# A change to a kernel

A Trainium2 kernel in Tile. Each change is traced through the code before it is run; then its result is given, and at the end why.

## The inputs

From the reference program:

~~~python
D_MODEL = 2048
BATCH = 1
SEQ = 256
DEPTH = 2
N_A_LAYERS = DEPTH // 2
N_B_LAYERS = DEPTH - N_A_LAYERS
CONV_WIDTH = 31
N_HEADS = 16
HEAD_DIM = D_MODEL // N_HEADS
D_FF = -(-(8 * D_MODEL) // (3 * 256)) * 256
BRANCHES = ((128, 1), (512, 4), (2048, 16))
BLOCK = 128
RMS_EPS = 1e-6
LN_EPS = 1e-5
kernel_name = "yoco_conformer_dilated_alibi"
_drawn_inputs = setup_inputs
def setup_inputs(seed: int = 0) -> dict:
    key = jax.random.key(seed)
    ks = jax.random.split(key, 24)
    D, F, W = D_MODEL, D_FF, CONV_WIDTH
    def dense(k, shape, fan_in):
        return jax.random.normal(k, shape, jnp.float32) * (fan_in ** -0.5)
    def gain(k, shape):
        return 1.0 + 0.02 * jax.random.normal(k, shape, jnp.float32)
    def bias(k, shape):
        return 0.02 * jax.random.normal(k, shape, jnp.float32)
    return {
        "x": jax.random.normal(ks[0], (BATCH, SEQ, D), jnp.float32),
        "a_norm_g": gain(ks[1], (N_A_LAYERS, D)),
        "conv_w1": dense(ks[2], (N_A_LAYERS, D, 2 * D), D),
        "conv_b1": bias(ks[3], (N_A_LAYERS, 2 * D)),
        "conv_dw": dense(ks[4], (N_A_LAYERS, W, D), W),
        "conv_dw_b": bias(ks[5], (N_A_LAYERS, D)),
        "conv_ln_g": gain(ks[6], (N_A_LAYERS, D)),
        "conv_ln_b": bias(ks[7], (N_A_LAYERS, D)),
        "conv_w2": dense(ks[8], (N_A_LAYERS, D, D), D),
        "conv_b2": bias(ks[9], (N_A_LAYERS, D)),
        "kv_norm_g": gain(ks[10], (D,)),
        "w_k": dense(ks[11], (D, D), D),
        "w_v": dense(ks[12], (D, D), D),
        "b_norm_g": gain(ks[13], (N_B_LAYERS, D)),
        "w_q": dense(ks[14], (N_B_LAYERS, D, D), D),
        "w_o": dense(ks[15], (N_B_LAYERS, D, D), D),
        "ffn_norm_g": gain(ks[16], (DEPTH, D)),
        "ffn_w_gate": dense(ks[17], (DEPTH, D, F), D),
        "ffn_w_up": dense(ks[18], (DEPTH, D, F), D),
        "ffn_w_down": dense(ks[19], (DEPTH, F, D), F),
        "final_norm_g": gain(ks[20], (D,)),
    }
def setup_inputs(seed=0):
    import zlib
    import numpy as np
    out = dict(_drawn_inputs(seed))
    spreads = {}
    factors = {'a_norm_g': 3.868,
     'conv_b1': 3.753,
     'conv_ln_g': 3.528,
     'conv_ln_b': 4.124,
     'kv_norm_g': 7.289,
     'b_norm_g': 8.0,
     'ffn_norm_g': 3.105,
     'final_norm_g': 2.864}
    for name, (base, spread) in spreads.items():
        noise = np.random.default_rng([zlib.crc32(name.encode()), seed]).standard_normal(out[name].shape)
        drawn = base * np.exp(spread * noise) if base else spread * noise
        out[name] = __import__('jax').numpy.asarray(drawn.astype(out[name].dtype))
    for name, factor in factors.items():
        out[name] = (out[name] * factor).astype(out[name].dtype)
    return out
~~~

## The kernel

This version passes the check below.

~~~python
from contextlib import ExitStack, nullcontext
import numpy as np
import concourse.bass as bass
import concourse.tile as tile
from concourse import mybir
from concourse._compat import with_exitstack
F32 = mybir.dt.float32
F32R = mybir.dt.float32r
AF = mybir.ActivationFunctionType
ALU = mybir.AluOpType
AX = mybir.AxisListType
PSUM = bass.MemoryType.PSUM
P = 128
D = 2048
S = 256
DT = D // P
F = 5632
FT = F // P
NH = 16
TAPS = 31
PAD = TAPS - 1
RMS_EPS = 1e-6
LN_EPS = 1e-5
SCALE = P ** -0.5
SLOPES = [2.0 ** (-8.0 * (h + 1) / NH) for h in range(NH)]
BRANCHES = ((128, 1), (512, 4), (2048, 16))
GK, NB = 4, 256
GKV, NBV = 2, 512
RAW, AHEAD = 4, 2
NATIVE = 4
TAPS_OF = [(6, 0)] * 14 + [(6, 0), (3, 16)]
_VEC = {}
_NV = 0
for _n, _w in (("a_g", DT), ("b1", 2 * DT), ("dw", DT * TAPS), ("dw_b", DT), ("ln_g", DT), ("ln_b", DT),
               ("b2", DT), ("kv_g", DT), ("b_g", DT), ("f0_g", DT), ("f1_g", DT), ("eps", 2)):
    _VEC[_n] = _NV
    _NV += _w
C_ONES, C_ID, C_DIST, C_CNT = 0, P, 2 * P, 5 * P
_NC = 8 * P
def _constants():
    c = np.zeros((P, _NC), np.float32)
    c[:, C_ONES:C_ONES + P] = 1.0 / D
    c[:, C_ID:C_ID + P] = np.eye(P, dtype=np.float32)
    p = np.arange(P)[:, None]
    k = np.arange(P)[None, :]
    for i, (qo, ko) in enumerate(((0, 0), (P, 0), (P, P))):
        dist = (p + qo) - (k + ko)
        cnt = np.zeros((P, P), np.float32)
        for window, dil in BRANCHES:
            cnt += (dist >= 0) & (dist % dil == 0) & (dist <= window)
        c[:, C_DIST + i * P:C_DIST + (i + 1) * P] = np.where(cnt > 0, dist, 1e30)
        c[:, C_CNT + i * P:C_CNT + (i + 1) * P] = cnt
    return c
FIRST, LINE = 16512, 512
def _up(n, k):
    return -(-n // k) * k
def _bc(ap, n):
    return ap.unsqueeze(1).broadcast_to([ap.shape[0], n, ap.shape[1]])
@with_exitstack
def trunk(ctx: ExitStack, tc: tile.TileContext, xT, vec, const, w1, w2, wk, wv, wq, wo, wg0, wu0, wd0, wg1, wu1, wd1, fing, out):
    nc = tc.nc
    fp = ctx.enter_context(tc.tile_pool(name="fp", bufs=1))
    vecs = fp.tile([P, _NV], F32, name="vecs")
    small = {n: [fp.tile([P, 8], F32, name=f"{n}{i}") for i in range(k)] for n, k in (("table", 2), ("rstdn", 1), ("den", 3), ("m", 2), ("ss", 2))}
    turn = dict.fromkeys(small, 0)
    used_b = _up(4 * _NV, 32) + 32 * sum(map(len, small.values()))
    fp.tile([P, (_up(FIRST + used_b, LINE) - FIRST - used_b) // 4], F32, name="fill")
    def little(name, n):
        i = turn[name]
        turn[name] = (i + 1) % len(small[name])
        return small[name][i][:, 0:n]
    cp = ctx.enter_context(tc.tile_pool(name="cp", bufs=1))
    rp = ctx.enter_context(tc.tile_pool(name="rp", bufs=1))
    wp = ctx.enter_context(tc.tile_pool(name="wp", bufs=1))
    sp = ctx.enter_context(tc.tile_pool(name="sp", bufs=2))
    cst = cp.tile([P, _NC], F32, name="cst")
    nc.scalar.dma_start(vecs[:, 0:3 * DT], vec[:, 0:3 * DT])
    ones = cst[:, C_ONES:C_ONES + P]
    ident = cst[:, C_ID:C_ID + P]
    rms_eps, ln_eps = (vecs[:, _VEC["eps"] + i:_VEC["eps"] + i + 1] for i in range(2))
    distm = cst[:, C_DIST:C_DIST + 3 * P]
    cnt = cst[:, C_CNT:C_CNT + 3 * P]
    def v(name, i, n=1):
        o = _VEC[name] + i
        return vecs[:, o:o + n]
    hT = rp.tile([P, DT, S], F32, name="hT")
    def new_x(pool, name, n=DT):
        return pool.tile([P, n, 2, S], F32R, name=name)
    blocks = []
    def plan(w, u, kt_n, gk=GK):
        blocks.extend((w, u, g, gk) for g in range(kt_n // gk))
    for u in range(DT):
        plan(w1, u, DT)
    for g in range(DT // GK):
        blocks.extend((w2, u, g, GK) for u in range(2))
    for u in range(2, DT // 2):
        plan(w2, u, DT)
    for wg, wu, wd in ((wg0, wu0, wd0), (wg1, wu1, wd1)):
        for u in range(FT // 2):
            plan(wg, u, DT)
            plan(wu, u, DT)
        if wd is wd1:
            for c in range(D // NBV):
                plan(wd, c, FT, GKV)
        else:
            for u in range(DT // 2):
                plan(wd, u, FT)
            for c in range(D // NBV):
                plan(wv, c, DT, GKV)
            for w in (wk, wq, wo):
                for u in range(DT // 2):
                    plan(w, u, DT)
    ready = []
    used = [0]
    conv_pool = []
    def emit_block():
        i = len(ready)
        w, u, g, gk = blocks[i]
        shape = [P, gk, GK * NB // gk]
        native = NATIVE if g == 0 and (w is w1 or w is w2 and u < 2) else 0
        if native:
            raw = conv_pool[0].tile(shape, F32, name="rawn", bufs=2)
        else:
            raw = wp.tile(shape, F32, name="raw", bufs=RAW)
        hi = lo = None
        if native < gk:
            hi = wp.tile(shape, F32R, name="whi", bufs=AHEAD + 1)
            lo = wp.tile(shape, F32R, name="wlo", bufs=AHEAD + 1)
        src = w[u, g].rearrange("p (k n) -> p k n", k=gk)
        step = gk if i >= DT // GK else 1 if i == 0 else 2
        for s in range(0, gk, step):
            if i < DT // GK:
                load_x(GK * g + s, step)
            part = slice(s, s + step)
            nc.sync.dma_start(raw[:, part, :], src[:, part, :])
            part = slice(max(s, native), s + step)
            if part.start < part.stop:
                nc.scalar.copy(hi[:, part, :], raw[:, part, :])
                eng = nc.gpsimd if (w is w1 and i >= 6) or (w is w2 and u < 2 and (u, g) in ((0, 1), (1, 1), (0, 2))) else nc.vector
                eng.tensor_tensor(out=lo[:, part, :], in0=raw[:, part, :], in1=hi[:, part, :].bitcast(F32), op=ALU.subtract)
        ready.append((raw, hi, lo))
        if i == DT // GK - 1:
            x_loaded()
    def next_block(w, u, g, ahead=AHEAD):
        i = used[0]
        used[0] += 1
        assert blocks[i][:3] == (w, u, g)
        while len(ready) < min(len(blocks), i + 1 + ahead):
            emit_block()
        return ready[i]
    queue = []
    def later(n, fn):
        queue.append([n, fn])
    def tick():
        for e in queue:
            e[0] -= 1
        for e in [e for e in queue if e[0] < 0]:
            queue.remove(e)
            e[1]()
    def flush():
        while queue:
            tick()
    one = ctx.enter_context(tc.tile_pool(name="one", bufs=1, space=PSUM))
    psum = []
    narrow_first = [False]
    def block(bk, x, hi, lo, tiles, kt_n):
        def wide():
            for kt, j, m, ws in tiles:
                nc.tensor.matmul(bk[:, m, :, :], hi[:, j, ws], x[:, kt, :, :], start=kt == 0, stop=kt == kt_n - 1 and m_last,
                                 skip_group_check=True)
        def narrow():
            for kt, j, m, ws in tiles:
                nc.tensor.matmul(bk[:, m, 0, :], lo[:, j, ws], x[:, kt, 0, :], start=False, stop=kt == kt_n - 1 and not m_last,
                                 skip_group_check=True)
        m_last = narrow_first[0] and tiles[0][0] > 0
        for fn in (narrow, wide) if m_last else (wide, narrow):
            fn()
        narrow_first[0] = not m_last
    def bank2():
        return psum[-1].tile([P, 2, 2, S], F32, name="pp", bufs=2)
    def aux(shape):
        return psum[-1].tile(shape, F32, name="aux", bufs=3 if len(psum) > 1 else 5)
    def project(w, u, kt_n, x, xf=None):
        bk = psum[-1].tile([P, 2, S], F32, name="pp", bufs=2) if xf is not None else bank2()
        for g in range(kt_n // GK):
            raw, hi, lo = next_block(w, u, g)
            tiles = [(g * GK + j, j, m, slice(m * P, (m + 1) * P)) for j in range(GK) for m in range(2)]
            if xf is not None:
                for kt, j, m, ws in tiles:
                    first, last = kt == 0, kt == kt_n - 1
                    if kt < NATIVE:
                        passes = ((raw, xf[:, j, :]),)
                    else:
                        passes = ((hi, x[:, kt, 0, :]), (hi, x[:, kt, 1, :]), (lo, x[:, kt, 0, :]))
                    for i, (a, b) in enumerate(passes):
                        nc.tensor.matmul(bk[:, m, :], a[:, j, ws], b, start=first and m == 0 and i == 0,
                                         stop=last and i == len(passes) - 1, skip_group_check=True)
            else:
                block(bk, x, hi, lo, tiles, kt_n)
            tick()
        return bk
    def project_pair(w, xf, x, bks):
        parts = [next_block(w, u, 0, 0)[0] for u in range(2)]
        for s in range(0, GK, 2):
            for bk, raw in zip(bks, parts):
                for kt in (s, s + 1):
                    for m in range(2):
                        nc.tensor.matmul(bk[:, m, 0, :], raw[:, kt, m * P:(m + 1) * P], xf[:, kt, :], start=kt == 0, stop=False,
                                         skip_group_check=True)
            yield
        for g in range(1, DT // GK):
            for u, bk in enumerate(bks):
                hi, lo = next_block(w, u, g, 0)[1:]
                tiles = [(g * GK + j, j, m, slice(m * P, (m + 1) * P)) for j in range(GK) for m in range(2)]
                for wide in ((True, False), (False, True))[u]:
                    for kt, j, m, ws in tiles:
                        if not wide:
                            nc.tensor.matmul(bk[:, m, 0, :], lo[:, j, ws], x[:, kt, 0, :], start=False, stop=False, skip_group_check=True)
                        else:
                            nc.tensor.matmul(bk[:, m, :, :], hi[:, j, ws], x[:, kt, :, :], start=False, stop=kt == DT - 1,
                                             skip_group_check=True)
                yield
    def project_nat(w, c, x, kt_n=DT, done=None):
        n = kt_n // GKV
        held = AHEAD + 1 if done else 0
        if done:
            outs = [aux([P, NBV]) for _ in range(2)]
        else:
            bk = bank2()
            outs = [bk[:, t, :, :].rearrange("p a b -> p (a b)") for t in range(2)]
        def tiles(hi, lo, g, j, t):
            kt = g * GKV + j
            o = outs[t]
            ts = slice(t * P, (t + 1) * P)
            nc.tensor.matmul(o, x[:, kt, 0, ts], hi[:, j, :], start=kt == 0, stop=False)
            nc.tensor.matmul(o, x[:, kt, 0, ts], lo[:, j, :], start=False, stop=False)
            nc.tensor.matmul(o, x[:, kt, 1, ts], hi[:, j, :], start=False, stop=kt == kt_n - 1)
        for g in range(n - held):
            hi, lo = next_block(w, c, g)[1:]
            for j in range(GKV):
                for t in range(2):
                    tiles(hi, lo, g, j, t)
            tick()
        last = []
        for t in range(2) if done else ():
            for g in range(n - held, n):
                if t == 0:
                    last.append(next_block(w, c, g)[1:])
                for j in range(GKV):
                    tiles(*last[g - n + held], g, j, t)
            done(t, outs[t])
        return outs
    def collect(bk, pool, name, bufs):
        t = pool.tile([P, 2, S], F32, name=name, bufs=bufs)
        nc.scalar.copy(t, bk[:, :, 1, :])
        nc.vector.tensor_tensor(out=t, in0=bk[:, :, 0, :], in1=t, op=ALU.add)
        return t
    def split_scaled(x, i, g):
        nc.scalar.activation(x[:, i, 0, :], hT[:, i, :], AF.Identity, scale=g)
        nc.vector.scalar_tensor_tensor(out=x[:, i, 1, :], in0=hT[:, i, :], scalar=g, in1=x[:, i, 0, :].bitcast(F32),
                                       op0=ALU.mult, op1=ALU.subtract)
    def table(func, ins):
        with tc.issue_after(ins):
            nc.scalar.activation(little("table", 1), ones[:, 0:1], func)
    class Norm:
        def __init__(self):
            self.acc = sp.tile([P, 2, S], F32, name="sqacc", bufs=2)
            self.n = 0
        def add(self, pair, square=nc.scalar, add=nc.gpsimd):
            sq = sp.tile([P, 2, S], F32, name="sq") if self.n else self.acc
            if square is nc.scalar:
                nc.scalar.activation(sq, pair, AF.Square)
            else:
                square.tensor_tensor(out=sq, in0=pair, in1=pair, op=ALU.mult)
            if self.n:
                add.tensor_tensor(out=self.acc, in0=self.acc, in1=sq, op=ALU.add)
            self.n += 1
        def rstd(self):
            st = aux([P, S])
            for i in range(2):
                nc.tensor.matmul(st, ones, self.acc[:, i, :], start=i == 0, stop=i == 1)
            r = sp.tile([P, S], F32, name="rstd")
            nc.scalar.activation(r, st, AF.Sqrt, bias=rms_eps)
            nc.vector.reciprocal(r, r)
            self.r = r
        def rstd_nat(self):
            st = aux([P, 2])
            for t in range(2):
                for i in range(2):
                    nc.tensor.matmul(st[:, t:t + 1], self.acc[:, i, t * P:(t + 1) * P], ones[:, 0:1], start=i == 0, stop=i == 1)
            r = little("rstdn", 2)
            nc.scalar.activation(r, st, AF.Sqrt, bias=rms_eps)
            nc.vector.reciprocal(r, r)
            self.rn = r
    def residual(bk, u, bias, norm):
        h2 = hT[:, 2 * u:2 * u + 2, :]
        if bias is None:
            nc.vector.tensor_tensor(out=h2, in0=bk[:, :, 0, :], in1=h2, op=ALU.add)
        else:
            for i in range(2):
                nc.vector.scalar_tensor_tensor(out=h2[:, i, :], in0=bk[:, i, 0, :], scalar=v(bias, 2 * u + i), in1=h2[:, i, :],
                                               op0=ALU.add, op1=ALU.add)
        nc.vector.tensor_tensor(out=h2, in0=bk[:, :, 1, :], in1=h2, op=ALU.add)
        norm.add(h2)
    def out_proj(w, kt_n, x, bias, g, first=()):
        nx = new_x(rp, "x")
        norm = Norm()
        for u in range(DT // 2):
            residual(first[u] if u < len(first) else project(w, u, kt_n, x), u, bias, norm)
            for i in (2 * u, 2 * u + 1):
                split_scaled(nx, i, v(g, i))
        return nx, norm
    x = new_x(rp, "x")
    norm = Norm()
    with tc.tile_pool(name="cv", bufs=1) as cv, tc.tile_pool(name="cvu", bufs=1) as cvu:
        conv_psum = ExitStack()
        psum.append(conv_psum.enter_context(tc.tile_pool(name="psc", bufs=1, space=PSUM)))
        conv_pool.append(cv)
        cT = cv.tile([P, DT, S], F32, name="cT")
        xf = cv.tile([P, NATIVE, S], F32, name="xf")
        diag = cv.tile([P, TAPS_OF[-1][1], P], F32, name="diag", tag="z")
        up = cvu.tile([P, DT, PAD + S], F32, name="up")
        nc.gpsimd.memset(up[:, :, 0:PAD], 0.0)
        warm = little("table", 1)
        nc.scalar.activation(warm, up[:, 0, 0:1], AF.Identity)
        def load_x(kt, n):
            nc.sync.dma_start(hT[:, kt:kt + n, :], xT[:, kt:kt + n, :])
            for j in range(kt, kt + n):
                if j < NATIVE:
                    nc.vector.tensor_scalar(out=xf[:, j, :], in0=hT[:, j, :], scalar1=v("a_g", j), scalar2=None, op0=ALU.mult)
                else:
                    split_scaled(x, j, v("a_g", j))
        def x_loaded():
            nc.sync.dma_start(cst, const)
            nc.sync.dma_start(vecs[:, 3 * DT:], vec[:, 3 * DT:])
            for j in range(0, DT, 2):
                norm.add(hT[:, j:j + 2, :], *((nc.gpsimd, nc.gpsimd) if j < DT // 2 else (nc.scalar, nc.vector)))
        shift = None
        def glu(bk, j):
            nc.vector.tensor_tensor(out=bk, in0=bk, in1=_bc(norm.r, 2), op=ALU.mult)
            gate = cv.tile([P, S], F32, name="gate", bufs=2)
            sigmoid = nc.scalar.activation(gate, bk[:, 0, :], AF.Sigmoid, bias=v("b1", DT + j))
            nc.vector.scalar_tensor_tensor(out=up[:, j, PAD:], in0=bk[:, 1, :], scalar=v("b1", j), in1=gate, op0=ALU.add, op1=ALU.mult)
            return sigmoid.ins
        n_diag = TAPS_OF[-1][1]
        def set_diag(k):
            nc.scalar.activation(diag[:, k, :], ident, AF.Copy, scale=v("dw", (DT - 1) * TAPS + k))
        def conv(j):
            n_pool, n_pe = TAPS_OF[j]
            n_vec = TAPS - n_pool - n_pe
            acc = [aux([P, S]) for _ in range(3 if n_pe else 2)]
            parts = []
            leaves = 0
            def tap(k):
                return up[:, j, k:k + S], v("dw", j * TAPS + k)
            def on_pe():
                for k in range(n_pe):
                    nc.tensor.matmul(acc[2], diag[:, k, :], tap(k)[0], start=k == 0, stop=k == n_pe - 1)
            def on_vector(k, i):
                win, w = tap(k)
                if i < 2:
                    nc.scalar.activation(acc[i], win, AF.Copy, scale=w)
                else:
                    nc.vector.scalar_tensor_tensor(out=acc[i % 2], in0=win, scalar=w, in1=acc[i % 2], op0=ALU.mult, op1=ALU.add)
            def products(lo, hi):
                for k in range(lo, hi):
                    if k % 4 == 0:
                        parts.append(cv.tile([P, 4, S], F32, name="prod", bufs=3))
                    dst = parts[-1][:, k % 4, :]
                    if k == n_pool:
                        nc.scalar.activation(dst, shift, AF.Copy, scale=-1.0)
                    else:
                        win, w = tap(TAPS - n_pool + k)
                        if k == 0:
                            i = nc.scalar.activation(dst, win, AF.Identity, scale=w, bias=v("dw_b", j))
                        else:
                            i = nc.scalar.activation(dst, win, AF.Copy, scale=w)
                        last_product[:] = [i.ins]
            def step(n):
                if n == 0:
                    nonlocal leaves
                    leaves = n_pool + (shift is not None)
                if n == 0 and n_pe:
                    on_pe()
                vector = [i for i in range(n_vec) if i * 4 // n_vec == n]
                if n_pe:
                    for i in vector:
                        on_vector(n_pe + i, i)
                if n < 2:
                    products(*((0, 4) if n == 0 else (4, leaves)))
                if not n_pe:
                    for i in vector:
                        on_vector(n_pe + i, i)
                a = parts[0]
                if n == 2:
                    for q in range(4, leaves, 4):
                        m = min(4, leaves - q)
                        nc.gpsimd.tensor_tensor(out=a[:, 0:m, :], in0=a[:, 0:m, :], in1=parts[q // 4][:, 0:m, :], op=ALU.add)
                    for m in (2, 1):
                        nc.gpsimd.tensor_tensor(out=a[:, 0:m, :], in0=a[:, 0:m, :], in1=a[:, m:2 * m, :], op=ALU.add)
                if n == 3:
                    for i, b in enumerate(acc):
                        nc.vector.tensor_tensor(out=cT[:, j, :], in0=b, in1=cT[:, j, :] if i else a[:, 0, :], op=ALU.add)
            return step
        def set_shift():
            nonlocal shift
            st = aux([P, S])
            nc.tensor.matmul(st, ones, cT[:, 0, :], start=True, stop=True)
            shift = cv.tile([P, S], F32, name="shift")
            nc.scalar.activation(shift, st, AF.Copy, scale=float(DT))
        last_product = []
        st = one.tile([P, 2, S], F32, name="st", tag="one")
        left = []
        sqa = []
        def stats(j):
            if j in (0, DT - 3, DT - 2, DT - 1):
                sq = cv.tile([P, S], F32, name=f"sq{j}", bufs=1)
                nc.scalar.activation(sq, cT[:, j, :], AF.Square)
                if j == 0:
                    sqa.append(sq)
            else:
                sq = cv.tile([P, S], F32, name="sq", bufs=2)
                nc.scalar.activation(sq, cT[:, j, :], AF.Square)
                nc.gpsimd.tensor_tensor(out=sqa[0], in0=sqa[0], in1=sq, op=ALU.add)
            nc.tensor.matmul(st[:, 0, :], ones, cT[:, j, :], start=j == 0, stop=j == DT - 1, skip_group_check=True)
            if j == DT - 3:
                nc.tensor.matmul(st[:, 1, :], ones, sqa[0], start=False, stop=False, skip_group_check=True)
            if j >= DT - 3:
                nc.tensor.matmul(st[:, 1, :], ones, sq, start=False, stop=j == DT - 1, skip_group_check=True)
        for j in range(DT):
            bk = project(w1, j, DT, x, xf)
            if j == 0:
                norm.rstd()
                later(6, set_shift)
                later(8, lambda: nc.gpsimd.tensor_tensor(out=cT[:, 0:2, :], in0=cT[:, 0:2, :], in1=_bc(shift, 2), op=ALU.subtract))
            with tc.high_priority():
                sigmoid = glu(bk, j)
            step = conv(j)
            for n in range(4):
                later(n, lambda step=step, n=n: step(n))
            if 4 <= j < 13:
                with tc.issue_after(sigmoid):
                    for k in range((j - 4) * n_diag // 9, (j - 3) * n_diag // 9):
                        set_diag(k)
            if j < DT - 3:
                later(12, lambda j=j: stats(j))
            else:
                left.append(j)
        flush()
        table(AF.Sqrt, last_product[-1])
        for _ in range(3):
            emit_block()
        for j in left:
            stats(j)
        conv_psum.close()
        psum.append(ctx.enter_context(tc.tile_pool(name="ps", bufs=1, space=PSUM)))
        z = cv.tile([P, DT, 2, S], F32R, name="z", tag="z")
        bks = [bank2(), bank2()]
        pair = project_pair(w2, cT, z, bks)
        with tc.manual_schedule(engines={mybir.EngineType.Activation, mybir.EngineType.DVE, mybir.EngineType.Pool}):
            mu = cv.tile([P, S], F32, name="mu")
            rl = sp.tile([P, S], F32, name="rstd")
            groups = [(0, 1), (1, 1)] + [(j, 2) for j in range(2, DT, 2)]
            def centred(j, n, eng, m):
                c2 = cT[:, j:j + n, :]
                eng.tensor_tensor(out=c2, in0=c2, in1=_bc(m, n), op=ALU.subtract)
            def scaled(j, n):
                c2 = cT[:, j:j + n, :]
                nc.vector.tensor_tensor(out=c2, in0=c2, in1=_bc(st[:, 1, :], n), op=ALU.mult)
                for q in range(j, j + n):
                    nc.scalar.activation(cT[:, q, :], cT[:, q, :], AF.Silu, bias=v("ln_b", q), scale=v("ln_g", q))
            def parted(j, n):
                nc.vector.tensor_copy(z[:, j:j + n, 0, :], cT[:, j:j + n, :])
                nc.vector.tensor_tensor(out=z[:, j:j + n, 1, :], in0=cT[:, j:j + n, :], in1=z[:, j:j + n, 0, :].bitcast(F32), op=ALU.subtract)
            nc.scalar.activation(rl, st[:, 0, :], AF.Square)
            nc.scalar.copy(mu, st[:, 0, :])
            centred(*groups[0], nc.vector, st[:, 0, :])
            nc.vector.tensor_tensor(out=rl, in0=st[:, 1, :], in1=rl, op=ALU.subtract)
            nc.scalar.activation(rl, rl, AF.Sqrt, bias=ln_eps)
            centred(*groups[1], nc.vector, st[:, 0, :])
            for j, n in groups[5:]:
                centred(j, n, nc.gpsimd, mu)
            nc.vector.reciprocal(st[:, 1, :], rl)
            for i, (j, n) in enumerate(groups):
                if 2 <= i < 5:
                    centred(j, n, nc.vector, st[:, 0, :])
                scaled(j, n)
                if j in (1, 2):
                    next(pair)
                if j >= 8:
                    parted(j - 4, 2)
                if j == 10:
                    next(pair)
                    next(pair)
            emit_block()
            parted(12, 2)
            next(pair)
            parted(14, 2)
            next(pair)
            emit_block()
            emit_block()
            next(pair)
            next(pair)
            parted(0, 2)
            parted(2, 2)
        x, norm = out_proj(w2, DT, z, "b2", "f0_g", bks)
    silu = []
    def ffn_hidden(ff, wg, wu, x, norm):
        hid = new_x(ff, "hid", FT)
        for u in range(FT // 2):
            if u == 0:
                later(1, norm.rstd)
            bg = project(wg, u, DT, x)
            t = collect(bg, ff, "t", 4)
            nc.gpsimd.tensor_tensor(out=t, in0=t, in1=_bc(norm.r, 2), op=ALU.mult)
            silu.append(nc.scalar.activation(t, t, AF.Silu).ins)
            nc.gpsimd.tensor_tensor(out=t, in0=t, in1=_bc(norm.r, 2), op=ALU.mult)
            o = collect(project(wu, u, DT, x), ff, "t", 4)
            nc.vector.tensor_tensor(out=o, in0=o, in1=t, op=ALU.mult)
            nc.scalar.copy(hid[:, 2 * u:2 * u + 2, 0, :], o)
            nc.gpsimd.tensor_tensor(out=hid[:, 2 * u:2 * u + 2, 1, :], in0=o, in1=hid[:, 2 * u:2 * u + 2, 0, :].bitcast(F32),
                                    op=ALU.subtract)
        return hid
    with tc.tile_pool(name="ff", bufs=1) as ff:
        x, norm = out_proj(wd0, FT, ffn_hidden(ff, wg0, wu0, x, norm), None, "kv_g")
    with tc.tile_pool(name="at", bufs=1) as ap:
        vn = ap.tile([P, 2, D], F32, name="vn")
        kT = ap.tile([P, DT, S], F32, name="kT")
        o = new_x(ap, "o")
        def head(h, q):
            e = ap.tile([P, 3 * P], F32, name="e", bufs=3)
            den = little("den", 2)
            pT = ap.tile([P, 3, P], F32, name="pT", bufs=2)
            halves = ((0, slice(0, P)), (1, slice(P, 3 * P)))
            def weights():
                sc = aux([P, 3 * P])
                nc.tensor.matmul(sc[:, 0:P], q[:, 0:P], kT[:, h, 0:P], start=True, stop=True)
                nc.tensor.matmul(sc[:, P:3 * P], q[:, P:S], kT[:, h, :], start=True, stop=True)
                nc.vector.scalar_tensor_tensor(out=e, in0=distm, scalar=-SLOPES[h] / SCALE, in1=sc, op0=ALU.mult, op1=ALU.add)
                m = little("m", 2)
                for t, sl in halves:
                    nc.vector.tensor_reduce(out=m[:, t:t + 1], in_=e[:, sl], axis=AX.X, op=ALU.max)
                nc.vector.tensor_scalar(out=m, in0=m, scalar1=-SCALE, scalar2=None, op0=ALU.mult)
                for t, sl in halves:
                    nc.scalar.activation(e[:, sl], e[:, sl], AF.Exp, bias=m[:, t:t + 1], scale=SCALE)
                for t, sl in halves:
                    nc.vector.scalar_tensor_tensor(out=e[:, sl], in0=e[:, sl], scalar=1.0, in1=cnt[:, sl], op0=ALU.mult,
                                                   op1=ALU.mult, accum_out=den[:, t:t + 1])
                nc.vector.reciprocal(den, den)
                for t, sl in halves:
                    nc.scalar.activation(e[:, sl], e[:, sl], AF.Identity, scale=den[:, t:t + 1])
            def transpose():
                pt = one.tile([P, 3, P], F32, name="pt", tag="one")
                for a in range(3):
                    nc.tensor.transpose(pt[:, a, :], e[:, a * P:(a + 1) * P], ident)
                nc.scalar.copy(pT, pt)
            def values():
                po = aux([P, S])
                nc.tensor.matmul(po, vn[:, 0, h * P:(h + 1) * P], pT[:, 0:2, :], start=True, stop=False)
                nc.tensor.matmul(po[:, P:S], vn[:, 1, h * P:(h + 1) * P], pT[:, 2, :], start=False, stop=True)
                nc.scalar.copy(o[:, h, 0, :], po)
                nc.vector.tensor_tensor(out=o[:, h, 1, :], in0=po, in1=o[:, h, 0, :].bitcast(F32), op=ALU.subtract)
            for n, fn in zip((1, 3, 4) if h < NH - 2 else (0, 1, 2), (weights, transpose, values)):
                later(n, fn)
        later(1, norm.rstd)
        later(1, norm.rstd_nat)
        for c in range(D // NBV):
            bk = project_nat(wv, c, x)
            for t in range(2):
                nc.scalar.activation(vn[:, t, c * NBV:(c + 1) * NBV], bk[t], AF.Identity,
                                     scale=norm.rn[:, t:t + 1])
        for u in range(DT // 2):
            if u == DT // 2 - 1:
                for j in range(DT):
                    later(j // GK, lambda j=j: split_scaled(x, j, v("b_g", j)))
            t = collect(project(wk, u, DT, x), ap, "t", 3)
            nc.gpsimd.tensor_tensor(out=kT[:, 2 * u:2 * u + 2, :], in0=t, in1=_bc(norm.r, 2), op=ALU.mult)
        for u in range(DT // 2):
            qT = collect(project(wq, u, DT, x), ap, "t", 3)
            nc.vector.tensor_tensor(out=qT, in0=qT, in1=_bc(norm.r, 2), op=ALU.mult)
            for i in range(2):
                head(2 * u + i, qT[:, i, :])
        x, norm = out_proj(wo, DT, o, None, "f1_g")
    with tc.tile_pool(name="ff", bufs=1) as ff:
        hid = ffn_hidden(ff, wg1, wu1, x, norm)
        table(AF.Sqrt, silu[-1])
        both = new_x(rp, "x").bitcast(F32).rearrange("p t a s -> p (t a s)").rearrange("p (i t n) -> p i t n", i=2, t=2)
        hn, on = both[:, 0, :, :], both[:, 1, :, :]
        ss = [little("ss", 8) for t in range(2)]
        gain = []
        for c in range(D // NBV):
            gain.append(ff.tile([P, 2, S], F32, name="t", bufs=4).rearrange("p a b -> p (a b)"))
            nc.scalar.dma_start(gain[c], fing[:, c * NBV:(c + 1) * NBV])
        def turn_over(i, t):
            pt = aux([P, 4, P])
            for a in range(4):
                nc.tensor.transpose(pt[:, a, :], hT[:, 4 * i + a, t * P:(t + 1) * P], ident)
            nc.scalar.copy(hn[:, t, 4 * i * P:4 * (i + 1) * P], pt.rearrange("p a b -> p (a b)"))
        for i in range(DT // 4):
            for t in range(2):
                later(2 * i + t, lambda i=i, t=t: turn_over(i, t))
        def add(c, t, p):
            cs = slice(c * NBV, (c + 1) * NBV)
            nc.vector.tensor_tensor(out=hn[:, t, cs], in0=p, in1=hn[:, t, cs], op=ALU.add)
            nc.vector.scalar_tensor_tensor(out=on[:, t, cs], in0=hn[:, t, cs], scalar=1.0, in1=hn[:, t, cs], op0=ALU.mult, op1=ALU.mult,
                                           accum_out=ss[t][:, c:c + 1])
            if c < D // NBV - 1:
                nc.gpsimd.tensor_tensor(out=on[:, t, cs], in0=hn[:, t, cs], in1=gain[c], op=ALU.mult)
        for c in range(D // NBV - 1):
            bk = project_nat(wd1, c, hid, FT)
            for t in range(2):
                add(c, t, bk[t])
        for t in range(2):
            r = ss[t][:, 4:5]
            nc.vector.tensor_reduce(out=r, in_=ss[t][:, 0:3], axis=AX.X, op=ALU.add)
            nc.vector.tensor_scalar(out=r, in0=r, scalar1=1.0 / D, scalar2=RMS_EPS, op0=ALU.mult, op1=ALU.add)
        def done(t, p):
            c = D // NBV - 1
            add(c, t, p)
            r = ss[t][:, 5:6]
            nc.scalar.activation(r, ss[t][:, c:c + 1], AF.Sqrt, scale=1.0 / D, bias=ss[t][:, 4:5])
            nc.vector.reciprocal(r, r)
            for i, eng in ((0, nc.scalar), (2, nc.vector), (1, nc.scalar), (3, nc.vector)):
                cs = slice(i * NBV, (i + 1) * NBV)
                if i == c:
                    nc.vector.scalar_tensor_tensor(out=on[:, t, cs], in0=hn[:, t, cs], scalar=r, in1=gain[c], op0=ALU.mult, op1=ALU.mult)
                elif eng is nc.scalar:
                    nc.scalar.activation(on[:, t, cs], on[:, t, cs], AF.Identity, scale=r)
                else:
                    nc.vector.tensor_scalar(out=on[:, t, cs], in0=on[:, t, cs], scalar1=r, scalar2=None, op0=ALU.mult)
                (nc.scalar if eng is nc.scalar else nc.sync).dma_start(out[t, :, cs], on[:, t, cs])
        project_nat(wd1, D // NBV - 1, hid, FT, done)
def _rows(a):
    return np.ascontiguousarray(a.reshape(-1, P).T)
def _blocks(w, gk=GK, nb=NB):
    k, n = w.shape
    b = w.reshape(k // (gk * P), gk, P, n // nb, nb).transpose(3, 0, 2, 1, 4)
    return np.ascontiguousarray(b).reshape(n // nb, k // (gk * P), P, gk * nb)
def _layout(x, a_norm_g, conv_w1, conv_b1, conv_dw, conv_dw_b, conv_ln_g, conv_ln_b, conv_w2, conv_b2, kv_norm_g,
            w_k, w_v, b_norm_g, w_q, w_o, ffn_norm_g, ffn_w_gate, ffn_w_up, ffn_w_down, final_norm_g):
    dw = conv_dw[0].reshape(TAPS, DT, P).transpose(2, 1, 0).reshape(P, DT * TAPS)
    parts = [_rows(a_norm_g[0]), _rows(conv_b1[0]), dw, _rows(conv_dw_b[0]), _rows(conv_ln_g[0]), _rows(conv_ln_b[0]),
             _rows(conv_b2[0]), _rows(kv_norm_g), _rows(b_norm_g[0]), _rows(ffn_norm_g[0]), _rows(ffn_norm_g[1]),
             np.broadcast_to(np.float32([RMS_EPS, LN_EPS]), (P, 2))]
    w1 = conv_w1[0].reshape(D, 2, DT, P)[:, ::-1].transpose(0, 2, 1, 3).reshape(D, 2 * D)
    return {
        "xT": np.ascontiguousarray(x[0].T.reshape(DT, P, S).transpose(1, 0, 2)),
        "vec": np.ascontiguousarray(np.concatenate(parts, axis=1)),
        "const": _constants(),
        "w1": _blocks(w1), "w2": _blocks(conv_w2[0]), "wk": _blocks(w_k), "wv": _blocks(w_v, GKV, NBV), "wq": _blocks(w_q[0]),
        "wo": _blocks(w_o[0]),
        "wg0": _blocks(ffn_w_gate[0]), "wu0": _blocks(ffn_w_up[0]), "wd0": _blocks(ffn_w_down[0]),
        "wg1": _blocks(ffn_w_gate[1]), "wu1": _blocks(ffn_w_up[1]), "wd1": _blocks(ffn_w_down[1], GKV, NBV),
        "fing": np.ascontiguousarray(np.broadcast_to(final_norm_g, (P, D))),
    }
def kernel(**inputs):
    import concourse.bacc as bacc
    from concourse.bass_utils import run_bass_kernel_spmd
    arrays = _layout(**{n: np.asarray(a) for n, a in inputs.items()})
    nc = bacc.Bacc("TRN2", target_bir_lowering=False, num_devices=1)
    args = [nc.dram_tensor(n, a.shape, mybir.dt.from_np(a.dtype), kind="ExternalInput").ap() for n, a in arrays.items()]
    o = nc.dram_tensor("out", (2, P, D), F32, kind="ExternalOutput").ap()
    with tile.TileContext(nc) as tc:
        trunk(tc, *args, o)
    r = run_bass_kernel_spmd(nc, [arrays], core_ids=[0])
    got = r.results[0]["out"]
    return np.ascontiguousarray(got).reshape(1, S, D)
~~~

## The check

Each version is built for the chip and then run in the instruction-level simulator with its race detector on. The run must end, and the outputs must be finite and agree with the reference within bounds. A version can fail by a data race, a semaphore race, a deadlock, NaN or inf, wrong values, a read of memory that it has not written, or a refusal by the build. The simulator fills memory that was never written with NaN and refuses most reads of bytes that still belong to an earlier tile. Tile gives a tile its slot at its first write; tiles of one tag take their slots in the order in which the code first writes them, while other ready work may be reordered; a deadlock over slots is found when the kernel is built.

## Change 1, to the kernel above

~~~diff
--- before.py
+++ after.py
@@ -28,7 +28,7 @@
 GKV, NBV = 2, 512
 RAW, AHEAD = 4, 2
 NATIVE = 4
-TAPS_OF = [(6, 0)] * 14 + [(6, 0), (3, 16)]
+TAPS_OF = [(6, 0)] * 14 + [(6, 10), (3, 16)]
 _VEC = {}
 _NV = 0
 for _n, _w in (("a_g", DT), ("b1", 2 * DT), ("dw", DT * TAPS), ("dw_b", DT), ("ln_g", DT), ("ln_b", DT),
@@ -89,7 +89,9 @@
     blocks = []
     def plan(w, u, kt_n, gk=GK):
         blocks.extend((w, u, g, gk) for g in range(kt_n // gk))
-    for u in range(DT):
+    for g in range(DT // GK):
+        blocks.extend((w1, u, g, GK) for u in range(2))
+    for u in range(2, DT):
         plan(w1, u, DT)
     for g in range(DT // GK):
         blocks.extend((w2, u, g, GK) for u in range(2))
@@ -127,19 +129,20 @@
             hi = wp.tile(shape, F32R, name="whi", bufs=AHEAD + 1)
             lo = wp.tile(shape, F32R, name="wlo", bufs=AHEAD + 1)
         src = w[u, g].rearrange("p (k n) -> p k n", k=gk)
-        step = gk if i >= DT // GK else 1 if i == 0 else 2
+        with_x = w is w1 and u == 0
+        step = gk if not with_x else 1 if g == 0 else 2
         for s in range(0, gk, step):
-            if i < DT // GK:
+            if with_x:
                 load_x(GK * g + s, step)
             part = slice(s, s + step)
             nc.sync.dma_start(raw[:, part, :], src[:, part, :])
             part = slice(max(s, native), s + step)
             if part.start < part.stop:
                 nc.scalar.copy(hi[:, part, :], raw[:, part, :])
-                eng = nc.gpsimd if (w is w1 and i >= 6) or (w is w2 and u < 2 and (u, g) in ((0, 1), (1, 1), (0, 2))) else nc.vector
+                eng = nc.gpsimd if (w is w1 and u > 1) or (w is w2 and u < 2 and (u, g) in ((0, 1), (1, 1), (0, 2))) else nc.vector
                 eng.tensor_tensor(out=lo[:, part, :], in0=raw[:, part, :], in1=hi[:, part, :].bitcast(F32), op=ALU.subtract)
         ready.append((raw, hi, lo))
-        if i == DT // GK - 1:
+        if with_x and g == DT // GK - 1:
             x_loaded()
     def next_block(w, u, g, ahead=AHEAD):
         i = used[0]
@@ -180,25 +183,30 @@
         return psum[-1].tile([P, 2, 2, S], F32, name="pp", bufs=2)
     def aux(shape):
         return psum[-1].tile(shape, F32, name="aux", bufs=3 if len(psum) > 1 else 5)
-    def project(w, u, kt_n, x, xf=None):
-        bk = psum[-1].tile([P, 2, S], F32, name="pp", bufs=2) if xf is not None else bank2()
+    def project(w, u, kt_n, x):
+        bk = bank2()
         for g in range(kt_n // GK):
-            raw, hi, lo = next_block(w, u, g)
-            tiles = [(g * GK + j, j, m, slice(m * P, (m + 1) * P)) for j in range(GK) for m in range(2)]
-            if xf is not None:
-                for kt, j, m, ws in tiles:
-                    first, last = kt == 0, kt == kt_n - 1
-                    if kt < NATIVE:
-                        passes = ((raw, xf[:, j, :]),)
-                    else:
-                        passes = ((hi, x[:, kt, 0, :]), (hi, x[:, kt, 1, :]), (lo, x[:, kt, 0, :]))
-                    for i, (a, b) in enumerate(passes):
-                        nc.tensor.matmul(bk[:, m, :], a[:, j, ws], b, start=first and m == 0 and i == 0,
-                                         stop=last and i == len(passes) - 1, skip_group_check=True)
-            else:
-                block(bk, x, hi, lo, tiles, kt_n)
+            hi, lo = next_block(w, u, g)[1:]
+            block(bk, x, hi, lo, [(g * GK + j, j, m, slice(m * P, (m + 1) * P)) for j in range(GK) for m in range(2)], kt_n)
             tick()
         return bk
+    def project_mixed(w, units, x, xf):
+        bks = [aux([P, 2, S]) if i else psum[-1].tile([P, 2, S], F32, name="pp", bufs=2) for i in range(len(units))]
+        for g in range(DT // GK):
+            for u, bk in zip(units, bks):
+                raw, hi, lo = next_block(w, u, g)
+                for j in range(GK):
+                    kt = g * GK + j
+                    for m in range(2):
+                        if kt < NATIVE:
+                            passes = ((raw, xf[:, j, :]),)
+                        else:
+                            passes = ((hi, x[:, kt, 0, :]), (hi, x[:, kt, 1, :]), (lo, x[:, kt, 0, :]))
+                        for i, (a, b) in enumerate(passes):
+                            nc.tensor.matmul(bk[:, m, :], a[:, j, m * P:(m + 1) * P], b, start=kt == 0 and m == 0 and i == 0,
+                                             stop=kt == DT - 1 and i == len(passes) - 1, skip_group_check=True)
+                tick()
+        return bks
     def project_pair(w, xf, x, bks):
         parts = [next_block(w, u, 0, 0)[0] for u in range(2)]
         for s in range(0, GK, 2):
@@ -318,7 +326,7 @@
         conv_pool.append(cv)
         cT = cv.tile([P, DT, S], F32, name="cT")
         xf = cv.tile([P, NATIVE, S], F32, name="xf")
-        diag = cv.tile([P, TAPS_OF[-1][1], P], F32, name="diag", tag="z")
+        diag = cv.tile([P, sum(n for _, n in TAPS_OF), P], F32, name="diag", tag="z")
         up = cvu.tile([P, DT, PAD + S], F32, name="up")
         nc.gpsimd.memset(up[:, :, 0:PAD], 0.0)
         warm = little("table", 1)
@@ -334,7 +342,7 @@
             nc.sync.dma_start(cst, const)
             nc.sync.dma_start(vecs[:, 3 * DT:], vec[:, 3 * DT:])
             for j in range(0, DT, 2):
-                norm.add(hT[:, j:j + 2, :], *((nc.gpsimd, nc.gpsimd) if j < DT // 2 else (nc.scalar, nc.vector)))
+                norm.add(hT[:, j:j + 2, :], *((nc.gpsimd, nc.gpsimd) if j < 4 else (nc.scalar, nc.vector)))
         shift = None
         def glu(bk, j):
             nc.vector.tensor_tensor(out=bk, in0=bk, in1=_bc(norm.r, 2), op=ALU.mult)
@@ -342,23 +350,27 @@
             sigmoid = nc.scalar.activation(gate, bk[:, 0, :], AF.Sigmoid, bias=v("b1", DT + j))
             nc.vector.scalar_tensor_tensor(out=up[:, j, PAD:], in0=bk[:, 1, :], scalar=v("b1", j), in1=gate, op0=ALU.add, op1=ALU.mult)
             return sigmoid.ins
-        n_diag = TAPS_OF[-1][1]
-        def set_diag(k):
-            nc.scalar.activation(diag[:, k, :], ident, AF.Copy, scale=v("dw", (DT - 1) * TAPS + k))
+        on_diag = [(j, k) for j in range(DT) for k in range(TAPS_OF[j][1])]
+        n_diag = len(on_diag)
+        def set_diag(i):
+            j, k = on_diag[i]
+            nc.scalar.activation(diag[:, i, :], ident, AF.Copy, scale=v("dw", j * TAPS + k))
         def conv(j):
             n_pool, n_pe = TAPS_OF[j]
             n_vec = TAPS - n_pool - n_pe
-            acc = [aux([P, S]) for _ in range(3 if n_pe else 2)]
+            acc = [aux([P, S]) for _ in range(3 if j == DT - 1 else 2)]
+            pe_acc = acc[-1]
+            begun = n_pe > 0 and j < DT - 1
             parts = []
             leaves = 0
             def tap(k):
                 return up[:, j, k:k + S], v("dw", j * TAPS + k)
             def on_pe():
                 for k in range(n_pe):
-                    nc.tensor.matmul(acc[2], diag[:, k, :], tap(k)[0], start=k == 0, stop=k == n_pe - 1)
+                    nc.tensor.matmul(pe_acc, diag[:, on_diag.index((j, k)), :], tap(k)[0], start=k == 0, stop=k == n_pe - 1)
             def on_vector(k, i):
                 win, w = tap(k)
-                if i < 2:
+                if i < 2 and not (i and begun):
                     nc.scalar.activation(acc[i], win, AF.Copy, scale=w)
                 else:
                     nc.vector.scalar_tensor_tensor(out=acc[i % 2], in0=win, scalar=w, in1=acc[i % 2], op0=ALU.mult, op1=ALU.add)
@@ -383,12 +395,12 @@
                 if n == 0 and n_pe:
                     on_pe()
                 vector = [i for i in range(n_vec) if i * 4 // n_vec == n]
-                if n_pe:
+                if j == DT - 1:
                     for i in vector:
                         on_vector(n_pe + i, i)
                 if n < 2:
                     products(*((0, 4) if n == 0 else (4, leaves)))
-                if not n_pe:
+                else:
                     for i in vector:
                         on_vector(n_pe + i, i)
                 a = parts[0]
@@ -428,11 +440,13 @@
             if j >= DT - 3:
                 nc.tensor.matmul(st[:, 1, :], ones, sq, start=False, stop=j == DT - 1, skip_group_check=True)
         for j in range(DT):
-            bk = project(w1, j, DT, x, xf)
+            if j == 0:
+                first = project_mixed(w1, (0, 1), x, xf)
+            bk = first[j] if j < 2 else project_mixed(w1, (j,), x, xf)[0]
             if j == 0:
                 norm.rstd()
                 later(6, set_shift)
-                later(8, lambda: nc.gpsimd.tensor_tensor(out=cT[:, 0:2, :], in0=cT[:, 0:2, :], in1=_bc(shift, 2), op=ALU.subtract))
+                later(8, lambda: nc.gpsimd.tensor_tensor(out=cT[:, 0:3, :], in0=cT[:, 0:3, :], in1=_bc(shift, 3), op=ALU.subtract))
             with tc.high_priority():
                 sigmoid = glu(bk, j)
             step = conv(j)
~~~

### Trace

1. The hunks, in order.
 - `TAPS_OF`: unit 14 goes from (6, 0) to (6, 10).
 - `blocks`: units 0 and 1 of w1 alternate, (0,0), (1,0), (0,1), (1,1) and so on.
 - `emit_block`: `with_x` replaces the index test, the Pool rule becomes `u > 1`, and the `x_loaded()` trigger changes.
 - `project` loses its `xf` branch. `project_mixed` is new and takes a `pp` bank plus, for a second unit, an `aux` bank.
 - `diag` grows from 16 to 26 blocks, tag `z`.
 - `x_loaded`: squares move from Pool to ScalarE/VectorE from j = 4 on.
 - `on_diag`/`set_diag` are indexed by (unit, tap).
 - `conv`: accumulator count, `pe_acc`, `begun`, and the two conditions round `on_vector`.
 - Main loop: `first` serves units 0 and 1, and the shift is subtracted from `cT[:, 0:3, :]`.

2. Does consumption match the block list? For `units = (0, 1)`, `project_mixed` calls `next_block` as (0,0), (1,0), (0,1), (1,1), up to (1,3). The list is built with g outside and u inside, which is the same order. Units 2 to 15 come as `(j,)`, g = 0..3, as `plan` lists them. The assert on `blocks[i][:3]` holds at i = 0, 1, 2, at i = 8 (2,0), and at i = 63 (15,3).

3. Is x loaded before use? Emission of (0,0) calls `load_x` for kt 0..3 one at a time; (0,1) loads 4..7 in twos; (0,3) loads 12..15 and then calls `x_loaded()`. Unit 1's block g follows unit 0's block g, so its `xf` and `x` tiles are already written. `cst` is loaded inside `x_loaded()`, ahead of `norm.rstd()` and of every `set_diag`. Order holds.

4. Can the weight slots lock? `rawn` has two buffers: (0,0) and (1,0) take them, and the third, (2,0), is index 8, emitted at i = 6, after both users' matmuls are written. `whi` and `wlo` have three buffers; in the w1 phase `next_block` emits at most two blocks ahead of consumption. At i = 2 the blocks 2, 3 and 4 hold three slots, and block 5 comes after block 2's matmuls. No cycle appears.

5. PSUM: `[P, 2, S]` fp32 is 2048 bytes, one bank. In the conv phase there are `one` 1, `pp` 2 and `aux` 5, eight banks. Unit 1's product sits in an `aux` bank until `glu(bk, 1)` reads it, which needs only `norm.r`. `st` from `rstd` takes another, then units 0 and 1 need two accumulators each. That is six first writes over five slots, but the earliest frees after `glu(1)`, which waits on none of the later ones. No deadlock there.

6. `diag` at 26 × 128 × 4 = 13312 bytes shares tag `z`, whose tile is 16 × 2 × 256 × 4 = 32768 bytes. The slot is sized to the larger, so no growth.

7. Now `conv`'s `step`, as it stands after the change:
 `if j == DT - 1:` / `for i in vector: on_vector(n_pe + i, i)`
 `if n < 2:` / `products(...)`
 `else:` / `for i in vector: on_vector(n_pe + i, i)`.
 To which test does this `else` belong? The line before it at the same indentation is `if n < 2:`; the `if j == DT - 1:` statement was already ended by that line. So the `else` body runs when n is 2 or 3, for every j, and never when n is 0 or 1.

8. By hand, j = 0: `n_pool, n_pe = 6, 0`, `n_vec = 25`. The list `vector` is those i with `i * 4 // 25 == n`.
 - n = 0: i = 0..6. j is not 15, so the first loop is skipped. n < 2, so only `products(0, 4)` runs. Taps 0..6 are not issued.
 - n = 1: i = 7..12. Only `products(4, 6)` runs.
 - n = 2: i = 13..18. `on_vector(13, 13)` runs first.
 Inside `on_vector`, `if i < 2 and not (i and begun)` is false at i = 13, so the instruction is `nc.vector.scalar_tensor_tensor(out=acc[i % 2], ..., in1=acc[i % 2], ...)`.
 It reads `acc[1]`. The only starting writes of `acc[0]` and `acc[1]` were the ScalarE copies `nc.scalar.activation(acc[i], win, AF.Copy, scale=w)` at i = 0 and 1, which belong to n = 0 and were never issued.

9. Could another line initialise the accumulator? `on_pe` runs only with `n_pe` nonzero, which unit 0 lacks. `aux([P, S])` only names a tile. No memset appears. So `in1` reads PSUM that this tile has not written. For unit 0 the slot may be a fresh bank, whose contents were never written at all; for later units it may be a reused bank holding an earlier product, statistic or accumulator.

10. A middle unit, j = 7, has the same counts and the same unwritten read. Unit 14: `n_vec = 15`; `on_pe` at n = 0 writes `acc[1]`, but `acc[0]` starts with i = 8 at n = 2, again unwritten. Unit 15: `n_vec = 12`, and n = 2, 3 issue each tap twice, i = 6..11 counted double, a wrong value besides.

11. The remaining places, briefly. Shift: `set_shift` fires on the seventh tick. With unit 1 adding no tick, unit 2's `conv` starts at tick five with `shift` None and writes `cT` at tick eight; the ninth subtracts from 0:3, and unit 3 starts on that same tick with the shift set. That index is right. `on_diag` has 26 entries, spread in nine parts over j = 4..12, all before unit 14 uses them. These close.

12. Weighing. The build meets a normal dataflow, with out and in on one tile, so a slot is given at that instruction's write; nothing printed makes the builder refuse it. In simulation the first vector accumulation of unit 0 reads `acc[1]` without a prior write, on every schedule. That is forecast as the first failure: a read of unwritten memory. NaN appearing from the fill is the nearest alternative report; the skipped and doubled taps would give wrong values only if the run got further.

Verdict before the run: it reads memory that it has not written, or goes out of bounds (chance of passing: 2 in 100).

### Result

The version read memory that it had not written, or went out of bounds.

~~~text
RuntimeError: Attempt to read data for psum tensor aux_401 (id: 6) accessed memory that's uninitialized
~~~

## Trying a fix

Steps 7 to 9 already found this fault: the uninitialized PSUM tensor `aux_401` is likely one of the accumulators whose starting copies were never issued. The middle test must be the complement of `j == DT - 1`, so every tap runs once, after its step's products.

~~~diff
--- before.py
+++ after.py
@@ -401,5 +401,5 @@
                 if n < 2:
                     products(*((0, 4) if n == 0 else (4, leaves)))
-                else:
+                if j < DT - 1:
                     for i in vector:
                         on_vector(n_pe + i, i)
~~~

Units 0 to 14 now write `acc[0]` at i = 0; `acc[1]` starts by a copy, or in unit 14 by `on_pe`. Unit 15 issues its twelve taps once. The risk is slots: units 0 and 1 together need four `prod` tiles over three buffers and six `aux` tiles over five, but unit 0's sums and `glu(bk, 1)` free slots without needing the later tiles. The shift over 0:3 matches the ticks, so a pass is likely. Chance of passing: 88 in 100.

The patched version passed the check.

The run confirms that with `if j < DT - 1:` the build accepts the slot use and the values agree with the reference; it does not show which unit `aux_401` belonged to, and the patched version was not run on a chip. The words "after its step's products" hold for units 0 to 14 only: unit 15 issues each step's vector taps before its products. The patch cures the fault. It adds no order and gives up no part of the change: the ten PE taps of unit 14, the paired first units and the three-unit shift stay.

## Why change 1 failed

An `else` pairs with the nearest `if` at its indentation, whatever an earlier statement tested, and an accumulator that is read back as `in1` needs its starting write before any such instruction that adds to it. The first rule is Python's, the second follows from `in1=acc[i % 2]`. Before the change, `if not n_pe:` stood on its own.

A chip would be harmed (not run). By the code, units 0 to 13 lose 13 of 25 vector taps and their sums start on leftover data; the Trainium skill's PSUM page states that PSUM data is not reset within a process.

The trace in hindsight. The forecast before the first run was right, by the true cause. Step 7 decided it by binding the `else` to `if n < 2:`, and step 8's ranges recount correctly.

Step 5 is false in one phrase: `glu(1)` "waits on none of the later ones". `glu` reads `norm.r`, which `rstd` makes from `st`, the second of the six `aux` first writes. `st` has a slot of its own among the five, so no lock follows, and the patched version, which issues all the starting writes, was built and passed.

Step 12's choice of unit 0 is an inference that neither the message nor the second run confirms. The first result settles that the build accepts the program and that the unwritten read is reported before NaN or wrong values. Step 10's second fault, unit 15 issuing i = 6..11 twice, is absent from the patched version, where `if j < DT - 1:` excludes unit 15.

To carry over. When a standalone `if` becomes an `else`, find the test it now pairs with and run each step number through it. Check that the instruction that starts each accumulator is still issued before the first one that adds to it.
